# A change to a kernel

A Trainium2 kernel in Tile. Each change is traced through the code before it is run; then its result is given, and at the end why.

## The inputs

From the reference program:

~~~python
D_MODEL = 1024
BATCH = 1
SEQ = 512
DEPTH = 4
N_MIXERS = 3
EXPAND = 2
D_INNER = EXPAND * D_MODEL
CONF_KERNEL = 31
SHORT_KERNEL = 3
FOX_HEADS = 16
FOX_HEAD_DIM = D_INNER // FOX_HEADS
Q_BLOCK = 128
NORM_EPS = 1e-6
N_A = (DEPTH + 2) // 3
N_B = (DEPTH + 1) // 3
N_C = DEPTH // 3
kernel_name = "hybrid_conformer_fox_shortconv_trunk"
_drawn_inputs = setup_inputs
def setup_inputs(seed: int = 0) -> dict:
    key = jax.random.key(seed)
    ks = jax.random.split(key, 20)
    f32 = jnp.float32
    nrm = lambda k, shape, s: jax.random.normal(k, shape, f32) * s
    d, e, h = D_MODEL, D_INNER, FOX_HEADS
    return {
        "x": jax.random.normal(ks[0], (BATCH, SEQ, d), f32),
        "a_norm": 1.0 + nrm(ks[1], (N_A, d), 0.05),
        "a_w_in": nrm(ks[2], (N_A, d, 3 * e), d ** -0.5),
        "a_conv_w": nrm(ks[3], (N_A, CONF_KERNEL, e), CONF_KERNEL ** -0.5),
        "a_conv_b": nrm(ks[4], (N_A, e), 0.01),
        "a_ln_g": 1.0 + nrm(ks[5], (N_A, e), 0.05),
        "a_ln_b": nrm(ks[6], (N_A, e), 0.01),
        "a_w_out": nrm(ks[7], (N_A, e, d), e ** -0.5),
        "b_norm": 1.0 + nrm(ks[8], (N_B, d), 0.05),
        "b_w_in": nrm(ks[9], (N_B, d, 4 * e + h), d ** -0.5),
        "b_f_bias": 2.0 + nrm(ks[10], (N_B, h), 0.5),
        "b_q_norm": 1.0 + nrm(ks[11], (N_B, FOX_HEAD_DIM), 0.05),
        "b_k_norm": 1.0 + nrm(ks[12], (N_B, FOX_HEAD_DIM), 0.05),
        "b_w_out": nrm(ks[13], (N_B, e, d), e ** -0.5),
        "c_norm": 1.0 + nrm(ks[14], (N_C, d), 0.05),
        "c_w_in": nrm(ks[15], (N_C, d, 4 * e), d ** -0.5),
        "c_conv_w": nrm(ks[16], (N_C, SHORT_KERNEL, e), SHORT_KERNEL ** -0.5),
        "c_w_out": nrm(ks[17], (N_C, e, d), e ** -0.5),
    }
def setup_inputs(seed=0):
    import zlib
    import numpy as np
    out = dict(_drawn_inputs(seed))
    spreads = {}
    factors = {'a_conv_b': 4.901, 'a_ln_b': 8.0, 'b_q_norm': 4.501, 'b_k_norm': 5.144}
    for name, (base, spread) in spreads.items():
        noise = np.random.default_rng([zlib.crc32(name.encode()), seed]).standard_normal(out[name].shape)
        drawn = base * np.exp(spread * noise) if base else spread * noise
        out[name] = __import__('jax').numpy.asarray(drawn.astype(out[name].dtype))
    for name, factor in factors.items():
        out[name] = (out[name] * factor).astype(out[name].dtype)
    return out
~~~

## The kernel

This version passes the check below.

~~~python
import heapq
from contextlib import ExitStack
import numpy as np
import concourse.bass as bass
import concourse.tile as tile
from concourse import mybir
from concourse._compat import with_exitstack
from concourse.masks import make_identity
F32 = mybir.dt.float32
F32R = mybir.dt.float32r
AF = mybir.ActivationFunctionType
A = mybir.AluOpType
P = 128
T = 512
D = 1024
ND = D // P
E = 2048
NE = E // P
HD = 128
KC = 31
EPS = 1e-6
NEG = -1e30
LAYERS = ("A", "B", "C", "A")
LAG = 5
POOL_TAPS = 5
PE_TILES = (5, 10)
NL = (KC + 1) // 2
_VEC = {}
_n = 0
for _name, _w in (
    ("norm0", ND), ("norm1", ND), ("norm2", ND), ("norm3", ND),
    ("conv_w0", NE * KC), ("conv_w3", NE * KC),
    ("conv_b0", NE), ("conv_b3", NE),
    ("ln_g0", NE), ("ln_g3", NE), ("ln_b0", NE), ("ln_b3", NE),
    ("conv_bp0", 2 * len(PE_TILES)), ("conv_bp3", 2 * len(PE_TILES)),
    ("c_conv", NE * 3), ("q_norm", 1), ("k_norm", 1), ("f_bias", 1),
):
    _VEC[_name] = (_n, _w)
    _n += _w
NV = _n
def a_order():
    order = []
    for i in range(NE + LAG):
        if i < NE:
            order += [("val", i), ("gate", i)]
        if i >= LAG:
            order.append(("z", i - LAG))
    return order
def in_order(kind):
    if kind == "A":
        at = {"val": 0, "gate": NE, "z": 2 * NE}
        return [at[n] + i for n, i in a_order()]
    if kind == "B":
        return ["f"] + [n * NE + h for h in range(NE) for n in range(4)]
    return [n * NE + i for i in range(NE) for n in (0, 2, 1, 3)]
N_CHUNKS = sum(len(in_order(k)) + 16 for k in LAYERS)
class Weights:
    RAW, AHEAD = 3, 3
    def __init__(self, tc, pool, dram):
        self.nc, self.pool, self.dram = tc.nc, pool, dram
        self.raw, self.parts, self.at = {}, {}, 0
        self.n_load = self.n_split = 0
        self.lo_engines = None
    def _load(self):
        n = self.n_load
        t = self.pool.tile([P, 1024], F32, tag="w_raw", name=f"w_raw{n}", bufs=self.RAW)
        self.nc.sync.dma_start(t, self.dram[n])
        self.raw[n] = t
        self.n_load += 1
    def _split(self):
        n = self.n_split
        raw = self.raw.pop(n)
        hi = self.pool.tile([P, 1024], F32R, tag="w_hi", name=f"w_hi{n}", bufs=self.AHEAD + 1)
        lo = self.pool.tile([P, 1024], F32R, tag="w_lo", name=f"w_lo{n}", bufs=self.AHEAD + 1)
        self.nc.scalar.copy(hi, raw)
        self.lo_engines[n % len(self.lo_engines)].tensor_tensor(
            lo, raw, hi.bitcast(F32), A.subtract
        )
        self.parts[n] = (hi, lo)
        self.n_split += 1
    def load_ahead(self):
        while self.n_load < min(N_CHUNKS, self.n_split + self.RAW):
            self._load()
    def get(self):
        while self.n_split < min(N_CHUNKS, self.at + self.AHEAD + 1):
            self.load_ahead()
            self._split()
        self.load_ahead()
        p = self.parts.pop(self.at)
        self.at += 1
        return p
class Later:
    STEP = 8 * 0.216
    def __init__(self):
        self.now, self.n, self.todo = 0.0, 0, []
    def at(self, time, fn):
        heapq.heappush(self.todo, (time, self.n, fn))
        self.n += 1
    def after(self, steps, fn):
        self.at(self.now + (steps - 0.5) * self.STEP, fn)
    def step(self):
        self.now += self.STEP
        while self.todo and self.todo[0][0] <= self.now:
            heapq.heappop(self.todo)[2]()
    def drain(self):
        while self.todo:
            heapq.heappop(self.todo)[2]()
@with_exitstack
def trunk(ctx: ExitStack, tc: tile.TileContext, x, w, vec, pw, out):
    nc = tc.nc
    dve, act, pool, pe = nc.vector, nc.scalar, nc.gpsimd, nc.tensor
    keep = ctx.enter_context(tc.tile_pool(name="keep", bufs=1))
    big = ctx.enter_context(tc.tile_pool(name="big", bufs=1))
    stage = ctx.enter_context(tc.tile_pool(name="stage", bufs=1))
    ps = ctx.enter_context(tc.tile_pool(name="ps", bufs=1, space=bass.MemoryType.PSUM))
    scratch = ctx.enter_context(tc.tile_pool(name="scratch", bufs=1, space=bass.MemoryType.DRAM))
    PSUM_BUFS = {"mm": 3, "acc": 2, "tr": 2, "sum": 1}
    N_BIG = 69
    def psum(tag, name):
        return ps.tile([P, T], F32, tag=tag, name=name, bufs=PSUM_BUFS[tag])
    def slot(name, dt=F32):
        return big.tile([P, T], dt, tag="big", name=name, bufs=N_BIG)
    def small(name, n):
        return keep.tile([P, n], F32, name=name)
    vt = small("vt", NV)
    xs = [small(f"x{d}", T) for d in range(ND)]
    ws = Weights(tc, stage, w)
    ws.lo_engines = [pool]
    later = Later()
    n_norm = len(LAYERS) * ND
    nc.scalar.dma_start(vt[:, :n_norm], vec[:, :n_norm])
    ws.load_ahead()
    for d in range(ND):
        nc.scalar.dma_start(xs[d], x[d])
    nc.gpsimd.dma_start(vt[:, n_norm:], vec[:, n_norm:])
    def v(name, i=0, n=1):
        at, _ = _VEC[name]
        return vt[:, at + i : at + i + n]
    ones_d, ones_e, ones_h = small("ones_d", P), small("ones_e", P), small("ones_h", P)
    eps_t = small("eps_t", 1)
    pool.memset(ones_d, 1.0 / D)
    pool.memset(ones_e, 1.0 / E)
    pool.memset(ones_h, 1.0 / HD)
    pool.memset(eps_t, EPS)
    def split(src, name, lo_engine):
        hi, lo = slot(f"{name}_hi", F32R), slot(f"{name}_lo", F32R)
        act.copy(hi, src)
        lo_engine.tensor_tensor(lo, src, hi.bitcast(F32), A.subtract)
        return hi, lo
    def ln_exp():
        act.preload_act_table_set("natural_log_exp_and_others")
    def rsqrt(ms, dst, tmp):
        act.activation(dst, ms, AF.Ln, bias=eps_t, scale=1.0)
        act.activation(dst, dst, AF.Exp, scale=-0.5)
        dve.scalar_tensor_tensor(tmp, ms, EPS, dst, A.add, A.mult)
        dve.scalar_tensor_tensor(tmp, tmp, -0.5, dst, A.mult, A.mult)
        dve.scalar_tensor_tensor(dst, tmp, 1.5, dst, A.add, A.mult)
    def project(dst, h):
        hi, lo = ws.get()
        hh, hl = h
        for a, b in ((hi, hh), (hi, hl), (lo, hh)):
            for k in range(ND):
                pe.matmul(dst, a[:, k * P : (k + 1) * P], b[k],
                          start=a is hi and b is hh and k == 0, stop=a is lo and k == ND - 1)
            later.step()
    class Stream:
        def __init__(self, layer):
            self.layer = layer
            self.hh, self.hl = {}, {}
            self.ssq = slot(f"ssq{layer}")
            self.rstd = None
        def add(self, d):
            g = v(f"norm{self.layer}", d)
            a, b = slot(f"hh{self.layer}_{d}", F32R), slot(f"hl{self.layer}_{d}", F32R)
            act.activation(a, xs[d], AF.Copy, scale=g)
            dve.scalar_tensor_tensor(b, xs[d], g, a.bitcast(F32), A.mult, A.subtract)
            self.hh[d], self.hl[d] = a, b
            if d == 0:
                act.activation(self.ssq, xs[d], AF.Square)
            else:
                sq = slot("sq")
                act.activation(sq, xs[d], AF.Square)
                if d < ND - 1:
                    pool.tensor_tensor(self.ssq, self.ssq, sq, A.add)
                else:
                    self.last = sq
        def norm(self):
            ms = psum("sum", "ms")
            pe.matmul(ms, ones_d, self.ssq, start=True, stop=False)
            pe.matmul(ms, ones_d, self.last, start=False, stop=True)
            self.rstd = slot(f"rstd{self.layer}")
            ln_exp()
            rsqrt(ms, self.rstd, slot("nt"))
        def normalise(self):
            hh, hl = {}, {}
            for d in range(ND):
                f = slot("hn")
                dve.scalar_tensor_tensor(f, xs[d], v(f"norm{self.layer}", d), self.rstd,
                                         A.mult, A.mult)
                hh[d], hl[d] = split(f, f"hn{self.layer}_{d}", pool if d % 2 else dve)
            self.norm_parts = hh, hl
    def out_projection(layer, gh, gl, stages):
        last_layer = layer == len(LAYERS) - 1
        nxt = None if last_layer else Stream(layer + 1)
        half, pairs = ND // 2, NE // 2
        def make(stage, j):
            if 0 <= j < pairs and stage < len(stages):
                for k in (2 * j, 2 * j + 1):
                    stages[stage](k)
        def evac(d, acc):
            dve.tensor_tensor(xs[d], acc, xs[d], A.add)
            if last_layer:
                nc.sync.dma_start(out[d], xs[d])
            else:
                nxt.add(d)
        n = len(stages)
        for j in range(-n, 0):
            for s in range(n):
                make(s, j + n - s)
        accs = [psum("mm" if d < 3 else "tr", f"o{d}") for d in range(half)]
        for j in range(pairs):
            hi, lo = ws.get()
            for a, b in ((hi, gh), (hi, gl), (lo, gh)):
                for kk in range(2):
                    k = 2 * j + kk
                    for d in range(half):
                        c = kk * 512 + d * P
                        pe.matmul(accs[d], a[:, c : c + P], b[k],
                                  start=k == 0 and a is hi and b is gh,
                                  stop=k == NE - 1 and a is lo)
                later.step()
            for s in reversed(range(n)):
                make(s, j + n - s)
        for d in range(half):
            evac(d, accs[d])
        for d in range(half, ND):
            acc = psum("tr" if d == half else "mm", f"o{d}")
            for hf in range(2):
                hi, lo = ws.get()
                for a, b in ((hi, gh), (hi, gl), (lo, gh)):
                    for k in range(8):
                        pe.matmul(acc, a[:, k * P : (k + 1) * P], b[8 * hf + k],
                                  start=hf == 0 and k == 0 and a is hi and b is gh,
                                  stop=hf == 1 and k == 7 and a is lo)
                    later.step()
            evac(d, acc)
        return nxt
    def conformer(layer, st):
        ws.lo_engines = [pool]
        raw_ticks = 4
        def t_(tag, dt=F32):
            return slot(f"{tag}{layer}", dt)
        def cw(i, s):
            return v(f"conv_w{layer}", i * KC + KC - 1 - s)
        s1, s2, m0 = t_("s1"), t_("s2"), t_("m0")
        us, d2, sz, last = {}, {}, {}, []
        convs, shifted = [], set()
        def pool_part(i):
            u, pacc = us[i], t_("pacc")
            if 0 in d2:
                pool.tensor_copy(pacc[:, :1], m0[:, :1])
                first = 1
                shifted.add(i)
            else:
                pool.memset(pacc[:, :1], 0.0)
                act.activation(pacc[:, 1:], u[:, : T - 1], AF.Copy, scale=cw(i, 1))
                first = 2
            for s in range(first, POOL_TAPS + 1):
                p = t_("prod")
                act.activation(p[:, : T - s], u[:, : T - s], AF.Copy, scale=cw(i, s))
                base = m0 if s == 1 else pacc
                pool.tensor_tensor(pacc[:, s:], base[:, s:], p[:, : T - s], A.add)
            return pacc
        def conv(i, t):
            n_pool = 0 if i < 2 else POOL_TAPS
            pacc = []
            if n_pool:
                later.at(t, lambda: pacc.append(pool_part(i)))
            box = {"i": i, "ready": t + 2.2 * n_pool}
            def first():
                acc = box["acc"] = psum("acc" if i % 2 else "tr", f"cv{layer}_{i}")
                if pacc:
                    dve.scalar_tensor_tensor(acc, us[i], cw(i, 0), pacc[0], A.mult, A.add)
                else:
                    dve.tensor_scalar(acc, us[i], cw(i, 0), None, A.mult)
            def tap(s):
                acc = box["acc"]
                dve.scalar_tensor_tensor(acc[:, s:], us[i][:, : T - s], cw(i, s), acc[:, s:],
                                         A.mult, A.add)
            box["todo"] = [first] + [lambda s=s: tap(s) for s in range(n_pool + 1, KC)]
            convs.append(box)
        clock = {"dve": 0.0, "last": None}
        def run_taps(until):
            while convs and clock["dve"] < until:
                ready = [c for c in convs[:2] if c["ready"] <= max(clock["dve"], later.now - 1)]
                if not ready:
                    clock["dve"] += 0.5
                    continue
                c = ready[-1] if ready[0] is clock["last"] else ready[0]
                c["todo"].pop(0)()
                clock["dve"] += 0.65 if c is not clock["last"] else 0.78
                clock["last"] = c
                if not c["todo"]:
                    convs.remove(c)
                    later.at(clock["dve"] + 2.5, lambda c=c: finish(c["i"], c["acc"]))
        def conv_pe(i, t):
            n = PE_TILES.index(i)
            acc = psum("acc", f"cv{layer}_{i}")
            halves = []
            def phases():
                for g in range(2):
                    r = t_("phases")
                    pool.memset(r[:, : NL - 1], 0.0)
                    for ph in range(2):
                        act.copy(r[ph * 64 : ph * 64 + 64, NL - 1 : NL - 1 + T // 2],
                                 us[i][g * 64 : g * 64 + 64, ph::2])
                    halves.append(r)
            later.at(t, phases)
            jobs = []
            for g in range(2):
                for c in range(NL // 4):
                    m = t_("pw")
                    nc.sync.dma_start(m, pw[0 if layer == 0 else 1, n, g, c])
                    jobs += [(g, 4 * c + j, m[:, j * P : (j + 1) * P]) for j in range(4)]
            def some(k):
                for g, lag, m in jobs[k : k + 2]:
                    pe.matmul(acc[:, g * 256 : g * 256 + 256], m,
                              halves[g][:, NL - 1 - lag : NL - 1 - lag + T // 2],
                              start=lag == 0, stop=lag == NL - 1)
            for k in range(0, len(jobs), 2):
                later.at(t + 3 + 2.5 * (k // 2), lambda k=k: some(k))
            later.at(t + 5 + 2.5 * (len(jobs) // 2), lambda: finish(i, acc))
        def finish(i, acc):
            del us[i]
            d2[i] = t_(f"d{i}_")
            if i in PE_TILES:
                for g in range(2):
                    bias = v(f"conv_bp{layer}", 2 * PE_TILES.index(i) + g)
                    for ph in range(2):
                        rows = slice(ph * 64, ph * 64 + 64)
                        act.activation(d2[i][g * 64 : g * 64 + 64, ph::2],
                                       acc[rows, g * 256 : g * 256 + 256],
                                       AF.Identity, bias=bias[rows])
            else:
                act.activation(d2[i], acc, AF.Identity, bias=v(f"conv_b{layer}", i))
            if i == 0:
                mp = psum("sum", "m0p")
                pe.matmul(mp, ones_d, d2[0], start=True, stop=True)
                act.activation(m0, mp, AF.Copy, scale=-float(D) / P)
            if i not in shifted:
                pool.tensor_tensor(d2[i], d2[i], m0, A.add)
            if i == 0:
                pool.tensor_copy(s1, d2[i])
                act.activation(s2, d2[i], AF.Square)
                return
            sq = t_("sq")
            act.activation(sq, d2[i], AF.Square)
            if i < NE - 1:
                pool.tensor_tensor(s1, s1, d2[i], A.add)
                pool.tensor_tensor(s2, s2, sq, A.add)
            else:
                last.append(sq)
        def statistics():
            mp = psum("mm", "meanp")
            pe.matmul(mp, ones_e, s1, start=True, stop=False)
            pe.matmul(mp, ones_e, d2[NE - 1], start=False, stop=True)
            ep = psum("sum", "e2p")
            pe.matmul(ep, ones_e, s2, start=True, stop=False)
            pe.matmul(ep, ones_e, last[0], start=False, stop=True)
            mean, var, rstd = t_("mean"), t_("var"), t_("lnr")
            ln_exp()
            act.copy(mean, mp)
            dve.tensor_tensor(var, mp, mean, A.mult)
            dve.tensor_tensor(var, ep, var, A.subtract)
            rsqrt(var, rstd, t_("nt"))
            return mean, rstd
        def evac(name, i, acc, raw):
            if raw:
                f = t_("raw")
                clock["dve"] = max(clock["dve"], later.now) + 0.6
                dve.tensor_tensor(f, acc, st.rstd, A.mult)
                acc = f
            if name == "val":
                vals[i] = acc
            elif name == "gate":
                sg = t_("sg")
                act.activation(sg, acc, AF.Sigmoid)
                us[i] = t_("u")
                dve.tensor_tensor(us[i], vals.pop(i), sg, A.mult)
                clock["dve"] = max(clock["dve"], later.now + 0.7) + 0.6
                (conv_pe if i in PE_TILES else conv)(i, clock["dve"] + 0.3)
            else:
                sz[i] = t_(f"sz{i}_")
                act.activation(sz[i], acc, AF.Silu)
        vals = {}
        h = (st.hh, st.hl)
        def norm():
            st.norm()
            st.normalise()
            clock["dve"] = later.now + 12
        later.after(2, norm)
        order = a_order()
        held = 2
        for n, (name, i) in enumerate(order):
            if n == raw_ticks:
                h = st.norm_parts
            if n == len(order) - held:
                later.drain()
                run_taps(1e9)
                later.drain()
                mean, rstd = statistics()
            acc = psum("mm", f"{name}{layer}_{i}")
            project(acc, h)
            evac(name, i, acc, n < raw_ticks)
            run_taps(later.now + 4)
        gh, gl = {}, {}
        def centre(k):
            dve.tensor_tensor(d2[k], d2[k], mean, A.subtract)
            dve.tensor_tensor(d2[k], d2[k], rstd, A.mult)
        def gate(k):
            act.activation(d2[k], d2[k], AF.Silu, scale=v(f"ln_g{layer}", k),
                           bias=v(f"ln_b{layer}", k))
            pool.tensor_tensor(d2[k], d2[k], sz[k], A.mult)
        def parts(k):
            gh[k], gl[k] = split(d2[k], f"g{layer}_{k}", dve)
        return out_projection(layer, gh, gl, (centre, gate, parts))
    def attention(layer, st):
        ws.lo_engines = [pool]
        NB = T // P
        def t_(tag, dt=F32):
            return slot(f"{tag}{layer}", dt)
        ident, mask = small("ident", P), small("mask", P)
        gq, one = small("gq", 1), small("one", 1)
        ct = small("ct", NB * NE)
        stat = [(small(f"nmax{i}", NB), small(f"rsum{i}", NB)) for i in range(2)]
        make_identity(nc, ident)
        pool.memset(mask, 0.0)
        pool.affine_select(mask, mask, pattern=[[-1, P]], compare_op=A.is_ge, fill=NEG,
                           base=0, channel_multiplier=1)
        dve.tensor_scalar(gq, v("q_norm"), float(HD) ** -0.5, None, A.mult)
        pool.memset(one, 1.0)
        h_ = (st.hh, st.hl)
        cd = scratch.tile([NE, T], F32, name="cd")
        def forget(fp):
            ones_row = t_("ones_row")
            pool.memset(ones_row, 1.0)
            y, e, l, lp = t_("y"), t_("e"), t_("l"), t_("lp")
            dve.tensor_tensor(y, fp, st.rstd, A.mult)
            act.activation(e, y, AF.Abs, bias=v("f_bias"))
            act.activation(e, e, AF.Exp, scale=-1.0)
            act.preload_act_table_set("natural_log")
            act.activation(l, e, AF.Ln, bias=one)
            dve.tensor_scalar(lp, e, 1.0, 1.0, A.add, A.subtract)
            dve.tensor_tensor(e, e, lp, A.subtract)
            dve.tensor_tensor(l, l, e, A.add)
            dve.tensor_scalar(y, y, v("f_bias"), 0.0, A.add, A.min)
            dve.tensor_tensor(y, y, l, A.subtract)
            c = t_("c")
            dve.tensor_tensor_scan(c, ones_row, y, 0.0, A.mult, A.add)
            nc_ = t_("nc")
            dve.tensor_scalar(nc_, c, -1.0, None, A.mult)
            nc.sync.dma_start(cd, nc_[:NE, :])
            def transposed():
                ctp = psum("tr", "ctp")
                for j in range(NB):
                    pe.transpose(ctp[:, j * P : (j + 1) * P], c[:, j * P : (j + 1) * P], ident)
                for j in range(NB):
                    dve.tensor_copy(ct[:, j * NE : (j + 1) * NE], ctp[:, j * P : j * P + NE])
            later.after(3, transposed)
        gs, gh, gl = {}, {}, {}
        class Head:
            def __init__(self, h):
                self.h = h
                self.nmax, self.rsum = stat[h % 2]
                self.p, self.pt = {}, {}
            def tile(self, name, dt=F32):
                return t_(f"{name}{self.h}_", dt)
            def take(self, name):
                acc = psum("mm", f"{name}{self.h}")
                project(acc, h_)
                f = self.tile(f"{name}r")
                dve.tensor_tensor(f, acc, st.rstd, A.mult)
                setattr(self, name, f)
                return f
            def normalise(self, name, g):
                f = getattr(self, name)
                sq = self.tile("sq")
                act.activation(sq, f, AF.Square)
                def total():
                    ms = psum("sum", f"{name}s{self.h}")
                    pe.matmul(ms, ones_h, sq, start=True, stop=True)
                    r = self.tile("r")
                    rsqrt(ms, r, self.tile("nt"))
                    dve.scalar_tensor_tensor(f, f, g, r, A.mult, A.mult)
                    def parts():
                        setattr(self, name, split(f, f"{name}{self.h}", dve))
                    later.after(2, parts)
                later.after(2, total)
            def values(self):
                tp = psum("tr", f"vt{self.h}")
                for j in range(NB):
                    pe.transpose(tp[:, j * P : (j + 1) * P], self.v[:, j * P : (j + 1) * P], ident)
                self.v = split(tp, f"v{self.h}", dve)
            def logits(self, i):
                n = (i + 1) * P
                blk = slice(i * P, n)
                (qh, ql), (kh, kl) = self.q, self.k
                lp = psum("acc", f"lg{self.h}_{i}")
                for a, b in ((qh, kh), (qh, kl), (ql, kh)):
                    pe.matmul(lp[:, :n], a[:, blk], b[:, :n],
                              start=b is kh and a is qh, stop=a is ql)
                self.p[i] = self.tile(f"p{i}_")
                p = self.p[i][:, :n]
                at = i * NE + self.h
                dve.scalar_tensor_tensor(p, lp[:, :n], ct[:, at : at + 1], self.nc[:, :n],
                                         A.add, A.add)
                dve.tensor_tensor(p[:, i * P :], p[:, i * P :], mask, A.add)
                dve.tensor_reduce(self.nmax[:, i : i + 1], p, mybir.AxisListType.X, A.max,
                                  negate=True)
                act.activation(p, p, AF.Exp, bias=self.nmax[:, i : i + 1],
                               accum_out=self.rsum[:, i : i + 1])
            def scale(self):
                dve.reciprocal(self.rsum, self.rsum)
                for i in range(NB):
                    p = self.p[i][:, : (i + 1) * P]
                    dve.tensor_scalar(p, p, self.rsum[:, i : i + 1], None, A.mult)
            def transpose(self, j):
                n = (NB - j) * P
                tp = psum("tr", f"pt{self.h}_{j}")
                for i in range(j, NB):
                    pe.transpose(tp[:, (i - j) * P : (i - j + 1) * P],
                                 self.p[i][:, j * P : (j + 1) * P], ident)
                hi, lo = self.tile(f"pth{j}_", F32R), self.tile(f"ptl{j}_", F32R)
                act.copy(hi[:, :n], tp[:, :n])
                dve.tensor_tensor(lo[:, :n], tp[:, :n], hi[:, :n].bitcast(F32), A.subtract)
                self.pt[j] = hi, lo
            def mix(self):
                op = psum("sum", f"op{self.h}")
                for vp, tp in ((0, 0), (0, 1), (1, 0)):
                    for j in range(NB):
                        pe.matmul(op[:, j * P :], self.v[vp][:, j * P : (j + 1) * P],
                                  self.pt[j][tp][:, : (NB - j) * P],
                                  start=j == 0 and vp == tp == 0, stop=j == NB - 1 and vp == 1)
                gs[self.h] = self.z
                dve.tensor_tensor(self.z, op, self.z, A.mult)
            def run(self):
                self.nc = self.tile("nc")
                nc.sync.dma_start(self.nc, cd[self.h : self.h + 1, :].to_broadcast([P, T]))
                self.take("q")
                self.normalise("q", gq)
                self.take("k")
                self.normalise("k", v("k_norm"))
                self.take("v")
                later.after(2, self.values)
                z = self.take("z")
                act.activation(z, z, AF.Silu)
                ln_exp()
                later.after(1, lambda: self.logits(0))
                later.after(2, lambda: self.logits(1))
                later.after(3, lambda: self.logits(2))
                later.after(4, lambda: self.logits(3))
                later.after(5, self.scale)
                for j in range(NB):
                    later.after(6 + j, lambda j=j: self.transpose(j))
                later.after(10, self.mix)
        fp = psum("mm", "f")
        later.after(2, st.norm)
        project(fp, h_)
        forget(fp)
        ln_exp()
        for h in range(NE):
            Head(h).run()
        later.drain()
        def parts(k):
            gh[k], gl[k] = split(gs[k], f"g{layer}_{k}", dve)
        return out_projection(layer, gh, gl, (parts,))
    def short_conv(layer, st):
        ws.lo_engines = [pool, dve]
        def t_(tag, dt=F32):
            return slot(f"{tag}{layer}", dt)
        h = (st.hh, st.hl)
        gh, gl = {}, {}
        later.after(2, st.norm)
        for i in range(NE):
            up = psum("mm", f"u{i}")
            project(up, h)
            if i == 0:
                rstd2 = t_("rstd2")
                dve.tensor_tensor(rstd2, st.rstd, st.rstd, A.mult)
            u = t_("u")
            dve.tensor_tensor(u, up, rstd2, A.mult)
            cp = psum("mm", f"c{i}")
            project(cp, h)
            cu = t_("cu")
            dve.tensor_tensor(cu, cp, u, A.mult)
            acc, y = psum("acc", f"sc{i}"), t_("y")
            dve.tensor_scalar(acc, cu, v("c_conv", i * 3 + 2), None, A.mult)
            for s in (1, 2):
                dve.scalar_tensor_tensor(acc[:, s:], cu[:, : T - s], v("c_conv", i * 3 + 2 - s),
                                         acc[:, s:], A.mult, A.add)
            dve.tensor_tensor(y, acc, st.rstd, A.mult)
            bp = psum("mm", f"b{i}")
            project(bp, h)
            dve.tensor_tensor(y, bp, y, A.mult)
            zp = psum("mm", f"z{i}")
            project(zp, h)
            z = t_("z")
            dve.tensor_tensor(z, zp, st.rstd, A.mult)
            act.activation(z, z, AF.Silu)
            def gated(i=i, y=y, z=z):
                pool.tensor_tensor(y, y, z, A.mult)
                gh[i], gl[i] = split(y, f"g{layer}_{i}", dve)
            later.after(2, gated)
        later.drain()
        return out_projection(layer, gh, gl, ())
    st = Stream(0)
    for d in range(ND):
        st.add(d)
    mixers = {"A": conformer, "B": attention, "C": short_conv}
    for layer, kind in enumerate(LAYERS):
        st = mixers[kind](layer, st)
def _chunks_in(w, kind):
    w = np.asarray(w)
    out = []
    for n in in_order(kind):
        if n == "f":
            t = np.zeros((D, P), w.dtype)
            t[:, :NE] = w[:, 4 * E :]
        else:
            t = w[:, n * P : (n + 1) * P]
        out.append(t.reshape(ND, P, P).transpose(1, 0, 2).reshape(P, 1024))
    return out
def _chunks_out(w):
    w = np.asarray(w).reshape(NE, P, D)
    out = []
    for j in range(NE // 2):
        out.append(w[2 * j : 2 * j + 2, :, :512].transpose(1, 0, 2).reshape(P, 1024))
    for d in range(ND // 2, ND):
        for hf in range(2):
            out.append(w[8 * hf : 8 * hf + 8, :, d * P : (d + 1) * P]
                       .transpose(1, 0, 2).reshape(P, 1024))
    return out
def _two_phase(w):
    w = np.asarray(w)
    m = np.zeros((2, NL, 2, 64, 2, 64), w.dtype)
    c = np.arange(64)
    for g in range(2):
        for l in range(NL):
            for pi in range(2):
                for po in range(2):
                    s = 2 * l + po - pi
                    if 0 <= s < KC:
                        m[g, l, pi, c, po, c] = w[KC - 1 - s, g * 64 : g * 64 + 64]
    return m.reshape(2, 4, 4, P, P).transpose(0, 1, 3, 2, 4).reshape(2, 4, P, 4 * P)
def _columns(a):
    a = np.asarray(a)
    n = a.shape[0] // P
    return a.reshape(n, P, -1).transpose(1, 0, 2).reshape(P, -1)
def kernel(**inputs):
    import concourse.bacc as bacc
    from concourse.bass_utils import run_bass_kernel_spmd
    g = {n: np.asarray(a) for n, a in inputs.items()}
    chunks = []
    norms = []
    count = {"A": 0, "B": 0, "C": 0}
    for kind in LAYERS:
        j = count[kind]
        count[kind] += 1
        n = kind.lower()
        chunks += _chunks_in(g[f"{n}_w_in"][j], kind) + _chunks_out(g[f"{n}_w_out"][j])
        norms.append(g[f"{n}_norm"][j])
    f_bias = np.zeros((P,), g["b_f_bias"].dtype)
    f_bias[:NE] = g["b_f_bias"][0]
    vec = {f"norm{i}": _columns(a) for i, a in enumerate(norms)}
    for j, layer in enumerate((0, 3)):
        vec[f"conv_w{layer}"] = _columns(g["a_conv_w"][j].T)
        vec[f"conv_b{layer}"] = _columns(g["a_conv_b"][j])
        vec[f"ln_g{layer}"] = _columns(g["a_ln_g"][j])
        vec[f"ln_b{layer}"] = _columns(g["a_ln_b"][j])
        bias = np.asarray(g["a_conv_b"][j]).reshape(NE, 2, 1, 64).repeat(2, axis=2)
        vec[f"conv_bp{layer}"] = bias[list(PE_TILES)].reshape(-1, P).T
    vec["c_conv"] = _columns(g["c_conv_w"][0].T)
    vec["q_norm"] = g["b_q_norm"][0][:, None]
    vec["k_norm"] = g["b_k_norm"][0][:, None]
    vec["f_bias"] = f_bias[:, None]
    arrays = {
        "x": np.ascontiguousarray(g["x"][0].T.reshape(ND, P, T)),
        "w": np.ascontiguousarray(np.stack(chunks)),
        "vec": np.ascontiguousarray(np.concatenate([vec[n] for n in _VEC], axis=1)),
        "pw": np.stack([[_two_phase(g["a_conv_w"][j][:, i * P : (i + 1) * P])
                         for i in PE_TILES] for j in range(2)]),
    }
    nc = bacc.Bacc("TRN2", target_bir_lowering=False, num_devices=1)
    args = [
        nc.dram_tensor(n, a.shape, mybir.dt.from_np(a.dtype), kind="ExternalInput").ap()
        for n, a in arrays.items()
    ]
    args.append(nc.dram_tensor("out", (ND, P, T), F32, kind="ExternalOutput").ap())
    with tile.TileContext(nc) as tc:
        with tc.manual_schedule():
            trunk(tc, *args)
    r = run_bass_kernel_spmd(nc, [arrays], core_ids=[0])
    y = r.results[0]["out"]
    return np.ascontiguousarray(y.reshape(D, T).T)[None]
~~~

## The check

Each version is built for the chip and then run in the instruction-level simulator with its race detector on. The run must end, and the outputs must be finite and agree with the reference within bounds. A version can fail by a data race, a semaphore race, a deadlock, NaN or inf, wrong values, a read of memory that it has not written, or a refusal by the build. The simulator fills memory that was never written with NaN and refuses most reads of bytes that still belong to an earlier tile. Tile gives a tile its slot at its first write; tiles of one tag take their slots in the order in which the code first writes them, while other ready work may be reordered; a deadlock over slots is found when the kernel is built.

## Change 1, to the kernel above

~~~diff
--- before.py
+++ after.py
@@ -21,7 +21,7 @@
 EPS = 1e-6
 NEG = -1e30
 LAYERS = ("A", "B", "C", "A")
-LAG = 5
+LAG = 7
 POOL_TAPS = 5
 PE_TILES = (5, 10)
 NL = (KC + 1) // 2
@@ -278,7 +278,7 @@
                 later.at(t, lambda: pacc.append(pool_part(i)))
             box = {"i": i, "ready": t + 2.2 * n_pool}
             def first():
-                acc = box["acc"] = psum("acc" if i % 2 else "tr", f"cv{layer}_{i}")
+                acc = box["acc"] = bank(i)
                 if pacc:
                     dve.scalar_tensor_tensor(acc, us[i], cw(i, 0), pacc[0], A.mult, A.add)
                 else:
@@ -290,9 +290,14 @@
             box["todo"] = [first] + [lambda s=s: tap(s) for s in range(n_pool + 1, KC)]
             convs.append(box)
         clock = {"dve": 0.0, "last": None}
+        free, tag_of = ["acc", "tr", "acc", "tr"], {}
+        def bank(i):
+            tag_of[i] = free.pop()
+            return psum(tag_of[i], f"cv{layer}_{i}")
         def run_taps(until):
             while convs and clock["dve"] < until:
-                ready = [c for c in convs[:2] if c["ready"] <= max(clock["dve"], later.now - 1)]
+                ready = [c for c in convs[:2] if c["ready"] <= max(clock["dve"], later.now - 1)
+                         and ("acc" in c or free)]
                 if not ready:
                     clock["dve"] += 0.5
                     continue
@@ -305,8 +310,7 @@
                     later.at(clock["dve"] + 2.5, lambda c=c: finish(c["i"], c["acc"]))
         def conv_pe(i, t):
             n = PE_TILES.index(i)
-            acc = psum("acc", f"cv{layer}_{i}")
-            halves = []
+            halves, acc = [], []
             def phases():
                 for g in range(2):
                     r = t_("phases")
@@ -323,15 +327,18 @@
                     nc.sync.dma_start(m, pw[0 if layer == 0 else 1, n, g, c])
                     jobs += [(g, 4 * c + j, m[:, j * P : (j + 1) * P]) for j in range(4)]
             def some(k):
+                if not k:
+                    acc.append(bank(i))
                 for g, lag, m in jobs[k : k + 2]:
-                    pe.matmul(acc[:, g * 256 : g * 256 + 256], m,
+                    pe.matmul(acc[0][:, g * 256 : g * 256 + 256], m,
                               halves[g][:, NL - 1 - lag : NL - 1 - lag + T // 2],
                               start=lag == 0, stop=lag == NL - 1)
             for k in range(0, len(jobs), 2):
                 later.at(t + 3 + 2.5 * (k // 2), lambda k=k: some(k))
-            later.at(t + 5 + 2.5 * (len(jobs) // 2), lambda: finish(i, acc))
+            later.at(t + 5 + 2.5 * (len(jobs) // 2), lambda: finish(i, acc[0]))
         def finish(i, acc):
             del us[i]
+            free.append(tag_of.pop(i))
             d2[i] = t_(f"d{i}_")
             if i in PE_TILES:
                 for g in range(2):
@@ -405,8 +412,9 @@
             if n == raw_ticks:
                 h = st.norm_parts
             if n == len(order) - held:
-                later.drain()
-                run_taps(1e9)
+                while convs:
+                    later.drain()
+                    run_taps(clock["dve"] + 2)
                 later.drain()
                 mean, rstd = statistics()
             acc = psum("mm", f"{name}{layer}_{i}")
~~~

### Trace

1. The hunks in order.
 - `LAG = 7` moves the "z" projections later in `a_order()`.
 - `first()` takes its PSUM tile from `bank(i)` instead of by parity of `i`.
 - `free`, `tag_of` and `bank` are new: a list of four tags, two "acc" and two "tr". `run_taps` starts a new conv only if `free` is not empty.
 - `conv_pe` takes its bank in `some(0)` instead of at the call, and keeps it in a list `acc`.
 - `finish` returns the tag to `free`.
 - The end-of-stream drain becomes a loop of `later.drain()` and `run_taps(clock["dve"] + 2)`.

2. Does `LAG` leave weight order and device order equal? `in_order("A")` builds the host chunk order from `a_order()`, and `conformer` walks `order = a_order()`. The order has 14 entries for i=0..6, then 27 for i=7..15, then 7 z entries: 48, as before. The last two are z14 and z15, so at n=46 gate 15 (n=40) is long issued and `vals` is empty. `N_CHUNKS` is unchanged. Each z has its chunk in the same place on both sides.

3. Can `bank` hand out more tiles of a tag than `PSUM_BUFS` holds? The list starts with two of each tag, matching `"acc": 2, "tr": 2`. A tag returns only in `finish(i)`. It is appended before the ACT read of `acc` is issued, but no `bank` call occurs inside `finish`, so the read precedes the next tile's first write in the code. Before its out projection no other conformer tile uses "acc" or "tr": projections and mean use "mm"; ms, m0p and e2p use "sum". The eight banks 3+2+2+1 remain eight.

4. Can `free.pop()` in `some(0)` meet an empty list? `run_taps` guards its own starts, but `some` does not. The clock is run by hand: each project adds 3 × 1.728 = 5.184.
 - Norm sets `clock` to 15.46. Gate 0 (n=1) leaves 17.26 and conv 0 ready at 17.56. Gate 1 (n=3, now 20.74) leaves 22.04, conv 1 ready 22.34; after that trip conv 0 has 5 entries done, conv 1 has 2.
 - Then a plain tick gives 8 taps and a gate tick 5. After n=10 (now 57.02, clock 61.59) conv 0 has 29 and conv 1 has 25.
 - Gate 5 (n=11, now 62.21) sets clock 63.51, so `t`=63.81 and `some(0)` is due 66.81. Conv 0 completes at 66.11, with finish due 68.61. Held: conv 0 and conv 1. Two tags are free.
 - n=12 fires `some(0)` at now 67.39: three held. `run_taps` gives conv 2 the fourth. Conv 1 completes at 70.66, conv 3 is held back by the `free` test, and conv 2 runs alone.
 - n=13 fires finish(0); conv 3 takes that tag. No pop of an empty list.

5. The same for the second PE tile. Conv 2 completes at 105.0 and conv 3 at 110.85; finish(2) is due 107.5, finish(5) 63.81+5+40=108.81, finish(3) 113.35. Convs 4 and 6 then run four entries apart. At gate 10 (n=24, now 129.6) clock is 130.9 and `some(0)` is due 134.2, with only convs 4 and 6 holding banks, each far from its 26 entries. Two tags are free. Running all four banks out would need two convs completed and unfinished plus two successors begun; here neither conv 4 nor conv 6 has completed. Layer 3 has the same relative clock, since `norm` sets it from `later.now`.

6. Is the bank list filled before its uses? `some(0)` is at t+3, other calls at t+3+2.5m, finish at t+45; the heap pops by time. `acc[0]` is evaluated inside the lambdas. The groups g=0 and g=1 share a bank, but `jobs` lists all of g=0 first, so the g=1 start clears `has_written` bits when g=0 no longer accumulates. The Trainium skill's PSUM page says such a start clears bits, not data, so the first half survives.

7. Does finish order still initialise `s1`, `s2` and `m0` before use? finish(0) is due 68.61, before finish(1) at 73.16 and finish(5) at 108.81. `pool_part(2)`, (3) and (4) run at 32.7, 43.07 and 53.44, before `0 in d2`, and take the unshifted branch; `pool_part(6)` at 74.18 follows finish(0) and reads a written `m0`. `shifted` records which got it, so `m0` enters each tile once.

8. Is `pacc` filled when `first` runs? A box is ready at t+11, and `clock` leads `later.now` by at most about 4.7, so t has been reached. In the end loop, `later.drain()` comes first and runs every pending `pool_part`.

9. Does the end loop terminate, and leave anything unfinished? Each trip drains all finishes, so only begun members of `convs[:2]` hold banks; at least two tags are free. `run_taps` advances the clock by a tap or by 0.5 towards `ready`. When `convs` empties, the following `later.drain()` runs the last finish, filling `d2[15]` and `last[0]` before `statistics()`. finish(10), due about 176, is long done by n=46 (now about 238). The old `run_taps(1e9)` ran no finishes between its taps; the loop does.

10. Do the 69 "big" slots still suffice? At n=46: u and d2 together 16, waiting `pacc` 2, sz 14, norm parts 16, s1/s2/m0 3, about 51, plus a few temporaries. While PE tile 10 loads: 11 + 3 + 16 + 3 + 3, with 8 `pw`, 2 phases and temporaries, about 50. Later z entries lower the middle load. In the out projection 32 gate parts plus the next stream's 18 or so is unaffected by `LAG`. All these stay below 69.

11. Operand legality: the new "tr" use for PE matmuls is a [128, 512] F32 bank, the same shape as "acc". The DVE taps keep one PSUM tensor input, with `us[i]` in SBUF. Tile orders PE, DVE and ACT accesses to each bank through the tile dependencies.

12. Weighing: the riskiest new access is the unguarded `bank(i)` in `some(0)`. The hand-run clock finds two free tags at both PE tiles in both layers, and the tag return in `finish` keeps each tag at two live tiles. No fault survives; the forecast is a pass, with the remaining risk in the approximate slot and clock counts.

Verdict before the run: it passes the check (chance of passing: 88 in 100).

### Result

The version passed the check.

## Why change 1 passed

A near version deadlocked:

~~~text
DeadlockException: Deadlock detected!
Tile cv0_3_805 (needed by I-806, InstTensorScalarPtr from kernel.py::283) is waiting for a slot of tag 'acc' of pool 'ps' (bufs=2); all of that tag's slots are held by cv0_1_383, cv0_5_734.
Tile w_raw21_928 (needed by I-929, InstDMACopy from kernel.py::67) is waiting for a slot of tag 'w_raw' of pool 'stage' (bufs=3); all of that tag's slots are held by w_raw18_761, w_raw19_812, w_raw20_864.
Tile z0_0_967 (needed by I-974, InstMatmult from kernel.py::163) is waiting for a slot of tag 'mm' of pool 'ps' (bufs=3); all of that tag's slots are held by gate0_7_923, val0_6_756, val0_7_859.
[cut]
~~~

From that version to this one (the hunks that bear on the fault; 2 others are left out):

~~~diff
--- before.py
+++ after.py
@@ -279,5 +279,5 @@
             box = {"i": i, "ready": t + 2.2 * n_pool}
             def first():
-                acc = box["acc"] = psum("acc" if i % 2 else "tr", f"cv{layer}_{i}")
+                acc = box["acc"] = bank(i)
                 if pacc:
                     dve.scalar_tensor_tensor(acc, us[i], cw(i, 0), pacc[0], A.mult, A.add)
@@ -291,7 +291,12 @@
             convs.append(box)
         clock = {"dve": 0.0, "last": None}
+        free, tag_of = ["acc", "tr", "acc", "tr"], {}
+        def bank(i):
+            tag_of[i] = free.pop()
+            return psum(tag_of[i], f"cv{layer}_{i}")
         def run_taps(until):
             while convs and clock["dve"] < until:
-                ready = [c for c in convs[:2] if c["ready"] <= max(clock["dve"], later.now - 1)]
+                ready = [c for c in convs[:2] if c["ready"] <= max(clock["dve"], later.now - 1)
+                         and ("acc" in c or free)]
                 if not ready:
                     clock["dve"] += 0.5
@@ -306,6 +311,5 @@
         def conv_pe(i, t):
             n = PE_TILES.index(i)
-            acc = psum("acc", f"cv{layer}_{i}")
-            halves = []
+            halves, acc = [], []
             def phases():
                 for g in range(2):
@@ -324,13 +328,16 @@
                     jobs += [(g, 4 * c + j, m[:, j * P : (j + 1) * P]) for j in range(4)]
             def some(k):
+                if not k:
+                    acc.append(bank(i))
                 for g, lag, m in jobs[k : k + 2]:
-                    pe.matmul(acc[:, g * 256 : g * 256 + 256], m,
+                    pe.matmul(acc[0][:, g * 256 : g * 256 + 256], m,
                               halves[g][:, NL - 1 - lag : NL - 1 - lag + T // 2],
                               start=lag == 0, stop=lag == NL - 1)
             for k in range(0, len(jobs), 2):
                 later.at(t + 3 + 2.5 * (k // 2), lambda k=k: some(k))
-            later.at(t + 5 + 2.5 * (len(jobs) // 2), lambda: finish(i, acc))
+            later.at(t + 5 + 2.5 * (len(jobs) // 2), lambda: finish(i, acc[0]))
         def finish(i, acc):
             del us[i]
+            free.append(tag_of.pop(i))
             d2[i] = t_(f"d{i}_")
             if i in PE_TILES:
~~~

The easiest place to break is conv 3's start. In emission order conv 1 ends at clock 70.658 with `finish(1)` queued for 73.158. PE tile 5 has taken a bank at now 67.392, and conv 2 then takes the fourth. Here `and ("acc" in c or free)` holds conv 3 back until `finish(0)` has been emitted. `free.append(tag_of.pop(i))` then gives conv 3 that tag, so the read that empties its bank precedes its first write in the code.

The near version picks "acc" by parity and has no guard. By the same count, conv 3's first write is emitted before `finish(1)`, matching "cv0_3_805 ... held by cv0_1_383, cv0_5_734". The rest of the cycle is likely this, since the message does not name it: gate 6 writes `us[6]` on DVE behind the blocked instruction, and `d2[1]`, of the same tag "big", is first written after it, so `finish(1)` waits its turn. The deciding rules are one tag's first writes in code order, a slot held here until its last read, and each engine issuing in the written order under `tc.manual_schedule()`.

The first kernel had the same parity line. With `LAG = 5`, z 0 comes before val 6, so `finish(1)` is emitted before `us[6]` is written.

On a chip. No chip run of this version is shown, and a pass in the simulator leaves that open.

The trace in hindsight. Steps 3 and 4 decided it: each tag returns only where its read is issued, and the guard stops conv 3 with four banks held. The counts of 29 and 25 entries, 66.11, 70.66, 105.0 and 110.85 recompute.

Step 2 is false in "gate 15 (n=40)": gate 15 is n=39, and n=40 is z 8.

Step 8 is false in "leads `later.now` by at most about 4.7": `norm` sets the lead to 12, and `run_taps(later.now + 4)` permits up to 4.78. Its "A box is ready at t+11" is also false for convs 0 and 1, whose `n_pool` is 0 and which are ready at `t`. Those two have no `pacc`, and later boxes wait 11 past `t`, so its conclusion stands.

Step 10 rests on estimated slot counts; the pass settles them for this build, as it does the unguarded pop in `some(0)`. The trace did not examine first-write order across "big".

To carry over. When a change moves work in a hand-ordered stream whose tiles share tags, check that the read freeing a slot is emitted before the next tile's first write, and that no other tag's first-write order places that read behind the blocked engine.
